# A change to a kernel

A Trainium2 kernel in Tile. Each change is traced through the code before it is run; then its result is given, and at the end why.

## The inputs

From the reference program:

~~~python
D_MODEL = 1024
BATCH = 1
SEQ = 256
DEPTH = 2
N_META = 16
D_CONV = D_MODEL // 2
CONV_WIDTH = 3
D_ATTN = D_MODEL - D_CONV
ATTN_HEAD_DIM = 64
N_ATTN_HEADS = D_ATTN // (2 * ATTN_HEAD_DIM)
QK_W = N_ATTN_HEADS * 2 * ATTN_HEAD_DIM
V_W = N_ATTN_HEADS * 2 * ATTN_HEAD_DIM
D_IN = 3 * D_CONV + 2 * QK_W + V_W
ROPE_THETA = 10000.0
Q_BLOCK = 128
D_FF_DENSE = 2816
N_EXPERTS = 8
TOP_K = 2
D_FF_EXPERT = 3584
N_DENSE_LAYERS = (DEPTH + 1) // 2
N_MOE_LAYERS = DEPTH // 2
LN_EPS = 1e-5
RMS_EPS = 1e-5
DEEPNORM_ALPHA = (2 * DEPTH) ** 0.25
DEEPNORM_BETA = (8 * DEPTH) ** -0.25
kernel_name = 'hybrid_conv_diffattn_deepnorm_moe'
_drawn_inputs = setup_inputs
def setup_inputs(seed: int = 0) -> dict:
    key = jax.random.key(seed)
    ks = jax.random.split(key, 26)
    f32 = jnp.float32
    def nrm(k, shape, s):
        return jax.random.normal(k, shape, f32) * s
    def gain(k, shape):
        return 1.0 + 0.01 * jax.random.normal(k, shape, f32)
    return {
        'x': nrm(ks[0], (BATCH, SEQ, D_MODEL), 1.0),
        'meta_tokens': nrm(ks[1], (N_META, D_MODEL), 1.0),
        'ln_emb_g': gain(ks[2], (D_MODEL,)),
        'ln_emb_b': nrm(ks[3], (D_MODEL,), 0.01),
        'w_in': nrm(ks[4], (DEPTH, D_MODEL, D_IN), D_MODEL ** -0.5),
        'conv_w': nrm(ks[5], (DEPTH, CONV_WIDTH, D_CONV), CONV_WIDTH ** -0.5),
        'lambda_q1': nrm(ks[6], (DEPTH, ATTN_HEAD_DIM), 0.1),
        'lambda_k1': nrm(ks[7], (DEPTH, ATTN_HEAD_DIM), 0.1),
        'lambda_q2': nrm(ks[8], (DEPTH, ATTN_HEAD_DIM), 0.1),
        'lambda_k2': nrm(ks[9], (DEPTH, ATTN_HEAD_DIM), 0.1),
        'subln_g': gain(ks[10], (DEPTH, 2 * ATTN_HEAD_DIM)),
        'w_out': nrm(ks[11], (DEPTH, D_MODEL, D_MODEL), D_MODEL ** -0.5 * DEEPNORM_BETA),
        'ln_mix_g': gain(ks[12], (DEPTH, D_MODEL)),
        'ln_mix_b': nrm(ks[13], (DEPTH, D_MODEL), 0.01),
        'ln_ffn_g': gain(ks[14], (DEPTH, D_MODEL)),
        'ln_ffn_b': nrm(ks[15], (DEPTH, D_MODEL), 0.01),
        'w_gate_dense': nrm(ks[16], (N_DENSE_LAYERS, D_MODEL, D_FF_DENSE), D_MODEL ** -0.5),
        'w_up_dense': nrm(ks[17], (N_DENSE_LAYERS, D_MODEL, D_FF_DENSE), D_MODEL ** -0.5),
        'w_down_dense': nrm(ks[18], (N_DENSE_LAYERS, D_FF_DENSE, D_MODEL), D_FF_DENSE ** -0.5 * DEEPNORM_BETA),
        'w_router': nrm(ks[19], (N_MOE_LAYERS, D_MODEL, N_EXPERTS), D_MODEL ** -0.5),
        'w_gate_moe': nrm(ks[20], (N_MOE_LAYERS, N_EXPERTS, D_MODEL, D_FF_EXPERT), D_MODEL ** -0.5),
        'w_up_moe': nrm(ks[21], (N_MOE_LAYERS, N_EXPERTS, D_MODEL, D_FF_EXPERT), D_MODEL ** -0.5),
        'w_down_moe': nrm(ks[22], (N_MOE_LAYERS, N_EXPERTS, D_FF_EXPERT, D_MODEL), D_FF_EXPERT ** -0.5 * DEEPNORM_BETA),
    }
def setup_inputs(seed=0):
    import zlib
    import numpy as np
    out = dict(_drawn_inputs(seed))
    spreads = {}
    factors = {'ln_emb_g': 2.888,
     'lambda_q2': 4.388,
     'subln_g': 46.884,
     'ln_mix_g': 2.835,
     'ln_mix_b': 2.772,
     'ln_ffn_g': 2.853,
     'ln_ffn_b': 2.758}
    for name, (base, spread) in spreads.items():
        noise = np.random.default_rng([zlib.crc32(name.encode()), seed]).standard_normal(out[name].shape)
        drawn = base * np.exp(spread * noise) if base else spread * noise
        out[name] = __import__('jax').numpy.asarray(drawn.astype(out[name].dtype))
    for name, factor in factors.items():
        out[name] = (out[name] * factor).astype(out[name].dtype)
    return out
~~~

## The kernel

This version passes the check below. Parts that the changes do not touch are left out, as marked.

~~~python
import math
from collections import deque
from contextlib import ExitStack
import numpy as np
import concourse.bass as bass
import concourse.tile as tile
from concourse import mybir
F32 = mybir.dt.float32
F32R = mybir.dt.float32r
BF = mybir.dt.bfloat16
I32 = mybir.dt.int32
U32 = mybir.dt.uint32
AF = mybir.ActivationFunctionType
ALU = mybir.AluOpType
AX = mybir.AxisListType
PSUM = bass.MemoryType.PSUM
P = 128
D = 1024
NK = D // P
NMETA = 16
SEQ = 256
T = NMETA + SEQ
DFF = 2816
NF = DFF // P
NE = 8
DFE = 3584
# ... lines 27 to 33 stand in the diff
LAMBDA_INIT = [0.8 - 0.6 * math.exp(-0.3 * l) for l in range(2)]
C_ID, C_U, C_IOTA, C_PRE = 0, 128, 256, 384
C_COS, C_SIN, C_MASK = 384, 656, 928
C_W = 1056
def _consts():
    c = np.zeros((P, C_W), np.float32)
    p = np.arange(P)
    c[:, C_ID:C_ID + P] = np.eye(P)
    inv = (1.0 / (np.float32(10000.0) ** (np.arange(0, 64, 2, dtype=np.float32) / np.float32(64)))).astype(np.float32)
    ang = (np.arange(T, dtype=np.float32)[None, :] * inv[p % 32][:, None]).astype(np.float32)
    c[:, C_COS:C_COS + T] = np.cos(ang)
    c[:, C_SIN:C_SIN + T] = np.sin(ang) * np.where(p % 64 < 32, -1.0, 1.0)[:, None]
# ... lines 46 to 49 left out
V_EMB, V_MIX, V_FFN, V_CONV, V_SUB, V_FIN = 0, 16, 48, 64, 88, 90
# ... lines 51 to 53 left out
class Norm:
    def __init__(self, c0, g0, last):
        self.c0, self.g0, self.n, self.last, self.pm = c0, g0, T - c0, last, None
class Part:
    def __init__(self, hi, lo):
        self.hi, self.lo = hi, lo
class Weights:
    def __init__(self, nc, pool, nm):
        self.nc, self.pool, self.nm = nc, pool, nm
        self.units, self.split = [], {}
        self.loaded, self.nhi, self.nlo, self.used = 0, 0, 0, 0
        self.free, self.held = deque(), deque()
        self.limit = 1 << 30
        self.grow(pool, "raw", NRAW)
        self.raw = {}
    def add(self, src, a, b, cuts, loads=1):
        self.units.append((src, a, b, loads, cuts))
    def grow(self, pool, tag, n):
        self.free.extend([(pool, tag, n)] * n)
    def pump(self):
        while self.free and self.loaded < min(len(self.units), self.limit):
            self.load()
    def load(self, between=lambda i: None):
        src, a, b, loads, cuts = self.units[self.loaded]
        n, w = a * b, b // loads
        pool, tag, bufs = self.free.popleft()
        t = pool.tile([P, 2048], F32, tag=tag, bufs=bufs, name=self.nm("raw"))
        v, sv = (x.rearrange("p (a b) -> p a b", a=a) for x in (t[:, :n], src))
        for i in range(loads):
            self.nc.sync.dma_start(v[:, :, i * w:(i + 1) * w], sv[:, :, i * w:(i + 1) * w])
            between(i)
        self.raw[self.loaded] = v
        self.held.append((pool, tag, bufs))
# ... lines 87 to 94 stand in the diff
        if u not in self.raw:
            self.pump()
        raw = self.raw[u]
        a, b = raw.shape[1], raw.shape[2]
        if u not in self.split:
            hi = self.pool.tile([P, 2048], F32R, tag="whi", bufs=NSPL, name=self.nm("whi"))
            lo = self.pool.tile([P, 2048], F32R, tag="wlo", bufs=NSPL, name=self.nm("wlo"))
            self.split[u] = [t[:, :a * b].rearrange("p (a b) -> p a b", a=a) for t in (hi, lo)]
        ts = [raw] + self.split[u]
        if half is None:
            return [t.rearrange("p a b -> p (a b)") for t in ts]
        ks, cs = self.units[u][4][half]
        return [t[:, ks, cs] for t in ts]
    def hi(self):
        if self.nhi < self.room():
            raw, hi, lo = self.view(self.nhi // 2, self.nhi % 2)
            self.nc.scalar.activation(hi, raw, AF.Copy)
            self.nhi += 1
    def lo(self):
        if self.nlo < self.nhi:
            raw, hi, lo = self.view(self.nlo // 2, self.nlo % 2)
            self.nc.vector.tensor_tensor(lo, raw, hi.bitcast(F32), ALU.subtract)
            self.nlo += 1
            self.done()
    def done(self):
        if self.nlo % 2 == 0:
            self.free.append(self.held.popleft())
            self.pump()
    def put(self, n):
        for i in range(n):
            self.hi()
            self.lo()
    def fill(self):
        while self.nlo < min(2 * (self.used // 2 + NSPL), 2 * len(self.units)):
# ... lines 129 to 131 left out
            raw, hi, lo = self.view(self.nlo // 2, None)
            self.nc.scalar.activation(hi, raw, AF.Copy)
            self.nc.vector.tensor_tensor(lo, raw, hi.bitcast(F32), ALU.subtract)
# ... lines 135 to 137 left out
    def next(self):
        while self.nlo <= self.used:
            self.hi()
            self.lo()
        raw, hi, lo = self.view(self.used // 2, self.used % 2)
        self.used += 1
        return Part(hi, lo)
def body(tc, h0T, consts, vecs, lamv, w_in, w_out, w_gu, w_dn, w_r, mixgb, w_g, w_u, w_d, out, dbg=None):
    nc = tc.nc
    with ExitStack() as ctx:
        cp = ctx.enter_context(tc.tile_pool(name="cp", bufs=1))
# ... lines 149 to 154 left out
        def nm(s):
            uid[0] += 1
            return f"{s}_{uid[0]}"
        W = Weights(nc, wp, nm)
        cut_col = [(slice(0, NK), slice(0, P)), (slice(0, NK), slice(P, 2 * P))]
        cut_dn = [(slice(0, 6), slice(0, P)), (slice(6, 11), slice(0, P))]
        cut_moe = [(slice(0, 2), slice(0, 512)), (slice(2, 4), slice(0, 512))]
        for l in range(2):
            for i in range(12):
                W.add(w_in[l, i], NK, 256, cut_col, 2 if l == 0 and i == 0 else 1)
            for i in range(4):
                W.add(w_out[l, i], NK, 256, cut_col)
            if l == 0:
                for f in range(NF):
                    W.add(w_gu[f], NK, 256, cut_col)
                for m in range(NK):
                    for i in range(2):
                        W.add(w_dn[m, i], NF // 2, P, cut_dn)
        def moe_units(e, c, what):
            for i in range(2):
                W.add({"g": w_g, "u": w_u, "d": w_d}[what][e, c, i], 4, 512, cut_moe)
        prev = None
        for e in range(NE):
            for c in range(NCH):
# ... lines 179 to 187 left out
        h = cp.tile([P, NK, T], F32, name="h")
# ... lines 189 to 194 left out
        hht, hlt = ([hp.tile([P, NK // 2, T + 2], F32R, name=f"{n}{i}") for i in range(2)] for n in ("hh", "hl"))
# ... lines 196 to 204 left out
        iota = cst[:, C_IOTA:C_IOTA + P]
# ... lines 206 to 208 left out
        nc.vector.memset(ones_d, 1.0 / D)
# ... lines 210 to 215 left out
        def bank(tag="mm", bufs=3):
            return ps.tile([P, 512], F32, tag=tag, bufs=bufs, name=nm("ps"))
        def split(hi, lo, src):
            nc.scalar.activation(hi, src, AF.Copy)
            nc.vector.tensor_tensor(lo, src, hi.bitcast(F32), ALU.subtract)
        def block(o, w, xh, xl, first=True, last=True, k0=0, ks=None, lo_last=False, then=None):
            ka = w.hi.shape[1]
            ks = ks or range(ka)
            for i, k in enumerate(ks):
                nc.tensor.matmul(o, w.hi[:, k], xh(k0 + k), start=first and i == 0, stop=False)
                nc.tensor.matmul(o, w.hi[:, k], xl(k0 + k), start=False, stop=False)
                if not lo_last:
                    nc.tensor.matmul(o, w.lo[:, k], xh(k0 + k), start=False, stop=last and i == ka - 1)
                if then:
                    then(k)
            if lo_last:
                for i, k in enumerate(ks):
                    nc.tensor.matmul(o, w.lo[:, k], xh(k0 + k), start=False, stop=last and i == ka - 1)
        def tmp(tag, bufs=2):
            return pp.tile([P, T], F32, tag=tag, bufs=bufs, name=nm(tag))
        def vcol(c):
            return vec[:, c:c + 1]
        def ln_begin(c0, g0, last=False):
            S = Norm(c0, g0, last)
            S.ssq = tmp("lssq", 1)
            if not last:
                for j in range(2):
                    v = vec[:, g0:g0 + 16].rearrange("p (i j k) -> p j k i", i=2, j=2)[:, j]
                    dh, dl = hht[j][:, :, T:], hlt[j][:, :, T:]
                    nc.scalar.activation(dh, v, AF.Copy)
                    nc.vector.tensor_tensor(dl, v, dh.bitcast(F32), ALU.subtract)
            return S
        def ln_add(S, m, o):
            nc.vector.tensor_tensor(h[:, m, S.c0:], h[:, m, S.c0:], o, ALU.add)
        def ln_m0(S):
            n = S.n
            p = bank("t", 2)
            nc.tensor.matmul(p[:, :n], ones_d, h[:, 0, S.c0:], start=True, stop=True)
            S.m0 = tmp("lm0", 1)
            nc.scalar.activation(S.m0[:, :n], p[:, :n], AF.Copy, scale=float(NK))
        def ln_sub(S, k, eng):
            eng.tensor_tensor(h[:, k, S.c0:], h[:, k, S.c0:], S.m0[:, :S.n], ALU.subtract)
        def ln_split(S, m):
            n, dm = S.n, h[:, m, S.c0:]
            g = vcol(S.g0 + m)
            hi, lo = hh(m)[:, S.c0:T], hl(m)[:, S.c0:T]
            nc.scalar.activation(hi, dm, AF.Copy, scale=g)
            nc.vector.scalar_tensor_tensor(lo, dm, g, hi.bitcast(F32), op0=ALU.mult, op1=ALU.subtract)
        def ln_sq(S, m, eng=nc.gpsimd):
# ... lines 265 to 270 left out
            if m < 7:
                eng.tensor_tensor(S.ssq[:, :n], S.ssq[:, :n], S.sq7[:, :n], ALU.add)
        def ln_sd(S, m, eng=nc.vector):
            n, dm = S.n, h[:, m, S.c0:]
            if m == 2:
                S.sd = tmp("ls", 1)
                eng.tensor_tensor(S.sd[:, :n], h[:, 1, S.c0:], dm, ALU.add)
            elif m > 2:
                eng.tensor_tensor(S.sd[:, :n], S.sd[:, :n], dm, ALU.add)
        def ln_sum(S, k):
            if k == 1:
                S.pm = bank("t", 2)
# ... lines 283 to 288 left out
        def ln_stats(S):
            n = S.n
            pm = S.pm
            if pm is None:
                pm = bank("t", 2)
                nc.tensor.matmul(pm[:, :n], ones_d, S.sd[:, :n], start=True, stop=True)
            pe = bank("t", 2)
# ... lines 296 to 300 left out
            nc.scalar.activation(S.nmu[:, :n], pm[:, :n], AF.Copy, scale=-1.0)
            nc.vector.tensor_tensor(sq[:, :n], pe[:, :n], sq[:, :n], ALU.subtract)
            nc.scalar.activation(sq[:, :n], sq[:, :n], AF.Sqrt, bias=epst)
            nc.vector.reciprocal(S.rs[:, :n], sq[:, :n])
            S.ab = pp.tile([P, NK], F32, tag="ab", bufs=2, name=nm("ab"))
            nc.vector.tensor_scalar(S.ab, vec[:, S.g0 + 8:S.g0 + 16], ALPHA, None, op0=ALU.mult)
        def ln_mean(S, k):
            hk = h[:, k, S.c0:]
            nc.gpsimd.tensor_tensor(hk, hk, S.nmu[:, :S.n], ALU.add)
        def ln_norm(S, k):
            hk = h[:, k, S.c0:]
            nc.vector.scalar_tensor_tensor(hk, hk, vcol(S.g0 + k), S.rs[:, :S.n], op0=ALU.mult, op1=ALU.mult)
        def ln_direct(S, k):
            hk, b = h[:, k, S.c0:], vcol(S.g0 + 8 + k)
            hi, lo = hh(k)[:, S.c0:T], hl(k)[:, S.c0:T]
            nc.scalar.activation(hi, hk, AF.Identity, bias=b)
            nc.vector.scalar_tensor_tensor(lo, hk, b, hi.bitcast(F32), op0=ALU.add, op1=ALU.subtract)
        def ln_resid(S, k):
            hk = h[:, k, S.c0:]
            nc.scalar.activation(hk, hk, AF.Identity, bias=S.ab[:, k:k + 1], scale=ALPHA)
        def ln_apply(S, o, n0, bscale=1.0):
# ... lines 322 to 327 left out
            nc.vector.scalar_tensor_tensor(t[:, :n], S.nmu[:, n0 - S.c0:], c[:, 0:1], o[:, :n], op0=ALU.mult, op1=ALU.add)
# ... lines 329 to 331 left out
        class Slots:
            def __init__(self):
                self.hooks = {}
# ... lines 335 to 339 left out
        def ln_follow(S, Q, func, s0=0):
            Q.at(s0, ln_stats, S)
            Q.at(s0, table, func)
            for k in range(NK):
# ... lines 344 to 355 left out
        warm = bank("o", 1)
# ... lines 357 to 361 left out
        for k in range(8):
# ... lines 363 to 365 left out
            if k in (2, 6):
                W.hi()
        W.lo()
        W.lo()
        for k in range(8):
            ln_sq(S0, k, nc.vector)
            if k in (1, 5):
                W.hi()
            if k in (3, 7):
                W.lo()
# ... lines 376 to 384 left out
        def lambdas():
            p = bank("t", 2)
            nc.tensor.matmul(p[:, 0:4], ones_d[:64], lv[:, 0].rearrange("p a b -> p (a b)"), start=True, stop=True)
            nc.scalar.activation(lexp.rearrange("p a b -> p (a b)"), p[:, 0:4], AF.Exp, scale=float(D))
        def lambda_vals():
            for l in range(2):
                nc.vector.tensor_tensor(nlam[:, l:l + 1], lexp[:, l, 1:2], lexp[:, l, 0:1], ALU.subtract)
                nc.vector.tensor_scalar(nlam[:, l:l + 1], nlam[:, l:l + 1], -LAMBDA_INIT[l], None, op0=ALU.add)
                nc.vector.tensor_scalar(subg[:, l:l + 1], vcol(V_SUB + l), 1.0 - LAMBDA_INIT[l], None, op0=ALU.mult)
        def mixer(l, S, Q, before_out=None):
# ... lines 395 to 397 left out
            with tc.tile_pool(name=f"atz{l}", bufs=1) as zp:
# ... lines 399 to 450 left out
                def v_T(b):
                    vt = vts[b]
                    tp = bank("t", 2)
# ... lines 454 to 503 left out
                def diff(b):
                    ev = es_[b]
                    c = ap.tile([P, 3], F32, tag="cf", bufs=2, name=nm("cf"))
                    for p, ts in ((P, slice(0, 2)), (NMETA, slice(2, 3)))[:2 if l == 0 else 1]:
# ... lines 508 to 510 left out
                    for t, (q0, qn, kn) in enumerate(qt):
                        nc.vector.scalar_tensor_tensor(ev[t][:qn, 0], ev[t][:qn, 1], c[:qn, t:t + 1], ev[t][:qn, 0],
                                                       op0=ALU.mult, op1=ALU.add)
                aTs = {}
                def a_T(b):
                    ev = es_[b]
                    ta, tb = bank("t", 2), bank("t", 2)
# ... lines 518 to 524 left out
                    aT = aTs[b] = ap.tile([P, 656], F32, tag="aT", bufs=1, name=nm("aT"))
                    nc.vector.tensor_copy(aT[:, 400:656], ta[:, 0:256])
                    nc.vector.tensor_copy(aT[:NMETA, 144:272], ta[:NMETA, 256:384])
                    nc.scalar.activation(aT[:, 272:400], tb[:, 0:P], AF.Copy)
                    m0 = P if l == 0 else 144
                    nc.scalar.activation(aT[:NMETA, m0 - P:144], tb[:NMETA, m0:272], AF.Copy)
                def values(b):
                    aT = aTs[b]
                    o = bank("o", 1)
                    es = slice(b * P, (b + 1) * P)
                    x1, x0 = o[:, 0:P], o[:, P:2 * P]
                    nc.tensor.matmul(x1, aT[:NMETA, 144:272], vtok[:NMETA, 0, es], start=True, stop=False)
                    nc.tensor.matmul(x1, aT[:, 400:528], vtok[:, 1, es], start=False, stop=False)
                    nc.tensor.matmul(x1, aT[:, 528:656], vtok[:, 2, es], start=False, stop=True)
                    nc.tensor.matmul(x0, aT[:NMETA, 16:144], vtok[:NMETA, 0, es], start=True, stop=False)
                    nc.tensor.matmul(x0, aT[:, 272:400], vtok[:, 1, es], start=False, stop=True)
                    if l == 0:
                        nc.tensor.matmul(o[:NMETA, 2 * P:3 * P], aT[:NMETA, 0:16], vtok[:NMETA, 0, es], start=True, stop=True)
# ... lines 543 to 546 left out
                    for t, (q0, qn, kn) in enumerate(qt):
                        junk = ap.tile([P, P], F32, tag="jk", bufs=1, name=nm("jk"))
                        nc.scalar.activation(junk[:qn], ov[:qn, t], AF.Square, accum_out=zsq[:qn, b, t:t + 1])
                def head_rstd(b0, b1):
                    for p, ts in ((P, slice(0, 2)), (NMETA, slice(2, 3)))[:2 if l == 0 else 1]:
# ... lines 552 to 554 left out
                        nc.vector.scalar_tensor_tensor(r, zsq[:p, b0:b1, ts], 1.0 / P, r, op0=ALU.mult, op1=ALU.add)
                        nc.scalar.activation(r, r, AF.Sqrt)
                        nc.vector.reciprocal(r, r)
                def head_scale(b):
                    for t, (q0, qn, kn) in enumerate(qt):
                        z, r = zo[:qn, b, t], zrs[:qn, b, t:t + 1]
                        nc.scalar.activation(z, z, AF.Copy, scale=r)
                def head_out(b):
                    tp = bank("t", 2)
                    for t, (q0, qn, kn) in enumerate(qt):
                        nc.tensor.transpose(tp[:, q0:q0 + qn], zo[:qn, b, t], ident[:qn, :qn])
                    z, g = tp[:, c0:T], subg[:, l:l + 1]
                    hi, lo = zh[:, 4 + b, c0:], zl[:, b, c0:]
                    nc.scalar.activation(hi, z, AF.Copy, scale=g)
                    nc.vector.scalar_tensor_tensor(lo, z, g, hi.bitcast(F32), op0=ALU.mult, op1=ALU.subtract)
# ... lines 570 to 589 left out
                for i, (t, b) in enumerate(order):
# ... lines 591 to 593 left out
                    o = bank("s", 2) if l == 0 and i in (3, 4) else bank()
# ... lines 595 to 597 left out
                    def evict(i=i, o=o, n0=n0, t=t, b=b):
                        q = (l == 0 or i > 1) + (i >= NDEF)
                        r = result(i, o, n0, 0.125 if t == "q" else 1.0)
                        if q:
                            W.hi()
                        ev[t](r, b, t)
                        if q:
                            W.lo()
# ... lines 606 to 615 left out
                Sn = ln_begin(c0, V_MIX + 16 * l, last=(l == 1))
                Q = Slots()
                for m in range(NK):
                    w = W.next()
                    o = bank()
                    block(o[:, :nq], w, lambda k: zh[:, k, c0:], lambda k: (zl[:, k - 4] if k > 3 else zc[k])[:, c0:], ks=(4, 5, 0, 1, 6, 7, 2, 3))
# ... lines 622 to 625 left out
        def yield_block(S, Q, m, o):
            if S.last:
# ... lines 628 to 640 left out
        def last_block(S, m, o):
# ... lines 642 to 648 left out
            if m == 0:
                S.lp, S.gw = bank("o", 1), R["gw"]
# ... lines 651 to 663 left out
            if m == 7:
# ... lines 665 to 667 left out
                for j in range(2):
                    for i, t in enumerate((S.ssq, S.sq7)):
                        nc.tensor.matmul(S.lp[:, 32 + 2 * j:34 + 2 * j], t[:, j * P:(j + 1) * P], ones_d[:, 0:2],
                                         start=False, stop=(j == 1 and i == 1))
                R["tq"] = [[bank(), bank()], None]
# ... lines 673 to 675 left out
                R["tq"][1] = t = [bank("s", 2) for j in range(2)]
# ... lines 677 to 686 left out
        gw = R["gw"] = cp.tile([P, NK, 10], F32, name="gw")
        cw = cp.tile([P, 2 * NE], F32, name="cw")
        nmu, rs, nb = (cp.tile([P, 2], F32, name=n) for n in ("nmu2", "rs2", "nb2"))
        lg = cp.tile([P, 2, NE], F32, name="lg")
        ub = cp.tile([P, P], BF, name="ub")
        onb = cp.tile([P, P], BF, name="onb")
        pos = cp.tile([P, 2, NE], F32, name="pos")
        msk = cp.tile([P, 2, NE], BF, name="msk")
# ... lines 695 to 697 left out
        m12 = cp.tile([P, 2, 2, NE], F32, name="m12")
        gate = cp.tile([P, 2, NE], F32, name="gate")
# ... lines 700 to 702 left out
        cnti = cp.tile([P, 1 + NE], I32, name="cnti")
        cntp = cp.tile([P, NE], F32, name="cntp")
        rwx = ExitStack()
        rp = rwx.enter_context(tc.tile_pool(name="rw", bufs=1, side="right"))
        wr = rp.tile([P, NK, NE], F32, name="wr")
        nc.gpsimd.dma_start(wr.rearrange("p k e -> p (k e)"), w_r)
        bw = rp.tile([P, NK, 2 * NE], F32, name="bw")
        def router_consts():
            nc.vector.tensor_copy(ub, cst[:, C_U:C_U + P])
            nc.vector.memset(onb, 1.0)
            for i, o in ((0, bw[:, :, 0:NE]), (1, bw[:, :, NE:])):
                v = vec[:, V_MIX + 16 + 8 * i:V_MIX + 24 + 8 * i]
                nc.vector.tensor_tensor(o, wr, v.rearrange("p (k o) -> p k o", o=1).to_broadcast([P, NK, NE]), ALU.mult)
            nc.vector.tensor_copy(gw[:, :, 0:NE], bw[:, :, 0:NE])
            nc.vector.memset(gw[:, :, NE:], 1.0 / D)
        def router_sums():
            cwp = bank("t", 2)
            for k in range(NK):
                nc.tensor.matmul(cwp[:, :2 * NE], ones_d, bw[:, k, :], start=(k == 0), stop=(k == NK - 1))
            nc.vector.tensor_scalar(cw, cwp[:, :2 * NE], float(D), None, op0=ALU.mult)
# ... lines 723 to 726 left out
        with tc.tile_pool(name="dense", bufs=1) as dp:
# ... lines 728 to 730 left out
            for f in range(NF):
                sg = tmp("lsq")
                for i in range(2):
                    w = W.next()
                    o = bank()
# ... lines 736 to 739 left out
                    def evict(f=f, i=i, o=o, sl=sl, sg=sg):
                        q = (sl > 1) + (sl >= NDEF)
                        t, c = ln_apply(S1, o, 0) if sl < NDEF else (o[:, :T], None)
                        if q:
                            W.hi()
                        if i == 0 and c is None:
                            nc.scalar.activation(sg, t, AF.Silu)
                        elif i == 0:
                            nc.scalar.activation(sg, t, AF.Silu, bias=c)
                        elif c is None:
                            nc.vector.tensor_tensor(sg, sg, t, ALU.mult)
                        else:
                            nc.vector.scalar_tensor_tensor(sg, t, c, sg, op0=ALU.add, op1=ALU.mult)
                        if i == 1:
                            split(ah[:, f, :], al[:, f, :], sg)
                        if q:
                            W.lo()
# ... lines 757 to 762 left out
            for m in range(NK):
                o = bank()
                f = 0
                for i in range(4):
                    w = W.next()
                    block(o[:, :T], w, lambda k: ah[:, k, :], lambda k: al[:, k, :], i == 0, i == 3, f)
                    f += w.hi.shape[1]
# ... lines 770 to 776 left out
        def prefetch():
            hhx.close()
            W.pf = ctx.enter_context(tc.tile_pool(name="pf", bufs=1, side="right"))
            W.grow(W.pf, "pf", NPF)
# ... lines 781 to 788 left out
        nc.vector.tensor_tensor(rs, ex2, nb, ALU.subtract)
        nc.scalar.activation(rs, rs, AF.Sqrt, bias=epst)
        nc.vector.reciprocal(rs, rs)
        nc.vector.tensor_tensor(nb, nmu, rs, ALU.mult)
        for j in range(2):
            nc.vector.scalar_tensor_tensor(lg[:, j], cw[:, 0:NE], nmu[:, j:j + 1], st4[:, j, 0:NE],
                                           op0=ALU.mult, op1=ALU.add)
            nc.vector.scalar_tensor_tensor(lg[:, j], lg[:, j], rs[:, j:j + 1], cw[:, NE:],
                                           op0=ALU.mult, op1=ALU.add)
        for j in range(2):
            nc.vector.max(mx8[:, j], lg[:, j])
            nc.vector.max_index(ix8[:, j], mx8[:, j], lg[:, j])
        nc.vector.tensor_scalar(idx, ix8[:, :, 0:2], 1.0, None, op0=ALU.add)
        nc.vector.tensor_tensor(m12, iota[:, 0:NE].rearrange("p (a b e) -> p a b e", a=1, b=1).to_broadcast([P, 2, 2, NE]),
                                idx.rearrange("p a (b e) -> p a b e", e=1).to_broadcast([P, 2, 2, NE]), ALU.is_equal)
# ... lines 804 to 810 stand in the diff
                nc.sync.dma_start(gb[i][n], bass.AP(tensor=mixgb.tensor, offset=mixgb.offset + i * D + n * 512,
                                                      ap=[[0, P], [1, 512]]))
        acc = h.rearrange("p k t -> p (k t)")[:, 0:2 * D].rearrange("p (j d) -> p j d", j=2)
        for q in range(2):
            for j in range(2):
                nc.scalar.activation(ht[:, j, q * 512:(q + 1) * 512], R["tq"][q][j], AF.Identity,
                                     scale=rs[:, j:j + 1], bias=nb[:, j:j + 1])
        rk = bank("o", 1)
        nc.tensor.matmul(rk[:, 0:NE], ub, msk[:, 0], start=True, stop=True)
        nc.tensor.matmul(rk[:, NE:2 * NE], onb, msk[:, 0], start=True, stop=False)
        nc.tensor.matmul(rk[:, NE:2 * NE], ub, msk[:, 1], start=False, stop=True)
        nc.tensor.matmul(rk[:, 2 * NE:3 * NE], onb, msk[:, 0], start=True, stop=False)
        nc.tensor.matmul(rk[:, 2 * NE:3 * NE], onb, msk[:, 1], start=False, stop=True)
        nc.vector.scalar_tensor_tensor(pos.rearrange("p a b -> p (a b)"), rk[:, 0:2 * NE], 1.0,
                                       msk.rearrange("p a b -> p (a b)"), op0=ALU.add, op1=ALU.mult)
# ... lines 826 to 855 stand in the diff
            nc.vector.tensor_scalar(wts[:, :, 0], ex, 1.0, None, op0=ALU.add)
            nc.vector.reciprocal(wts[:, :, 0], wts[:, :, 0])
            nc.vector.tensor_tensor(wts[:, :, 1], ex, wts[:, :, 0], ALU.mult)
            for j in range(2):
                nc.vector.tensor_scalar(gate[:, j], m12[:, j, 0], wts[:, j, 0:1], None, op0=ALU.mult)
                nc.vector.scalar_tensor_tensor(gate[:, j], m12[:, j, 1], wts[:, j, 1:2], gate[:, j],
                                               op0=ALU.mult, op1=ALU.add)
        def wmm(o, xh, xl, whi, wlo, first, last):
            nc.tensor.matmul(o, xh, whi, start=first, stop=False)
            nc.tensor.matmul(o, xh, wlo, start=False, stop=False)
# ... lines 866 to 875 stand in the diff
                scatter(*pend.pop(0))
            W.fill()
        def act_T(act):
            tp = bank("t", 2)
            for f in range(4):
                nc.tensor.transpose(tp[:, f * P:(f + 1) * P], act[:, f * P:(f + 1) * P], ident)
            aTh = mp.tile([P, 512], F32R, tag="aT", bufs=4, name=nm("aTh"))
            aTl = mp.tile([P, 512], F32R, tag="aT", bufs=4, name=nm("aTl"))
            split(aTh, aTl, tp)
            return aTh, aTl
        def down_part(y, c, aT, n, p, then=None):
            w = W.next()
            for i in range(2):
                f = 2 * p + i
                fs = slice(f * P, (f + 1) * P)
                wmm(y[n], aT[0][:, fs], aT[1][:, fs], w.hi[:, i], w.lo[:, i],
                    c == 0 and f == 0, c == NCH - 1 and f == 3)
            if then:
                then()
            W.fill()
        def ysplit(y, n):
            yh = mp.tile([P, 512], F32R, tag="aT", bufs=4, name=nm("yh"))
            yl = mp.tile([P, 512], F32R, tag="aT", bufs=4, name=nm("yl"))
            split(yh, yl, y[n])
            return yh, yl
        def final_rows(i, n):
            t = bank("t", 2)
            for k in range(4):
                v = V_FIN + 8 * i + 4 * n + k
                nc.tensor.matmul(t[:, k * P:(k + 1) * P], vec[:, v:v + 1].to_broadcast([P, P]), ident,
                                 start=True, stop=True)
            nc.scalar.activation(finb[:, i, n * 512:(n + 1) * 512], t, AF.Copy)
# ... lines 908 to 914 stand in the diff
            nc.vector.scalar_tensor_tensor(a, o, gate[:, j, e:e + 1], a, op0=ALU.mult, op1=ALU.add)
        st = mp.tile([P, 2, 2, 6], F32, name="st")
        mv = mp.tile([P, 2, 2], F32, name="mv")
        rf, nmr = ([mp.tile([P, 1], F32, name=f"{n}{j}") for j in range(2)] for n in ("rf", "nmr"))
        def rstd(j):
            r = rf[j]
            nc.vector.bn_aggr(mv[:, j], st[:, j])
            nc.scalar.activation(r, mv[:, j, 1:2], AF.Sqrt, bias=epst)
        def final_scale(j):
            r = rf[j]
            nc.vector.reciprocal(r, r)
# ... lines 926 to 937 stand in the diff
                        if i == 0:
# ... lines 939 to 945 stand in the diff
                end = e == NE - 1 and c == NCH - 1
                og = bank()
                pact, act = act, mp.tile([P, 512], F32, tag="act", bufs=2, name=nm("act"))
                def silu():
                    nc.scalar.activation(act, og, AF.Silu)
# ... lines 951 to 962 stand in the diff
                    aT = act_T(pact)
                    pe, pc = prev
                    if pc == 0:
                        y[pe] = [bank("s", 2) for n in range(2)]
# ... lines 967 to 982 stand in the diff
                if end:
                    for n in range(2):
                        for p in range(2):
                            down_part(y[pe], pc, aT, n, p)
                        if n == 0:
                            aT2 = act_T(act)
                    for p in range(2):
                        down_part(y[e], c, aT2, 0, p)
                    ys = ysplit(y[e], 0)
                    down_part(y[e], c, aT2, 1, 0)
# ... lines 993 to 999 stand in the diff
                                stats(j, 1)
                                if j == 0:
                                    rstd(0)
                                    for q in ((0, 1), (1, 0), (1, 1)):
                                        final_rows(*q)
                            if n == j == 1:
                                final_scale(0)
                        if n == 0:
                            down_part(y[e], c, aT2, 1, 1)
                            stats(0, 0)
                            ys = ysplit(y[e], 1)
                            final_rows(0, 0)
                            stats(1, 0)
# ... lines 1013 to 1019 stand in the diff
                prev = (e, c)
                if e == 0 and c == 3:
                    gates()
                if e == 0 and c == 0:
                    residual()
                    gather_T(0)
# ... lines 1026 to 1032 stand in the diff
            sel = mp.tile([P, 2, P], F32, tag="sel", bufs=1, name=nm("osel"))
            for j in range(2):
                p2 = mp.tile([P, 1], F32, tag="p2", bufs=2, name=nm("p2"))
                nc.vector.tensor_scalar(p2, pos[:, j, e:e + 1], -float(P), None, op0=ALU.add)
                nc.vector.tensor_scalar(sel[:, j, :], iota, p2, None, op0=ALU.is_equal)
# ... lines 1038 to 1047 stand in the diff
                nc.tensor.transpose(tp[:, j * P:(j + 1) * P], sel[:, j, :], ident)
            nc.vector.tensor_copy(so.rearrange("p j t -> p (j t)"), tp[:, :2 * P])
            def raw(src):
                r = W.pf.tile([P, 2048], F32, tag="pf", bufs=NPF, name=nm("oraw"))
                nc.sync.dma_start(r, src)
                return r.rearrange("p (a b) -> p a b", a=4)
            yo = [bank("s", 2) for n in range(2)]
            for c in range(NCH):
                ogu = []
                for src in (w_g, w_u):
                    o = bank()
                    for kh in range(2):
                        r = raw(src[e, c, kh])
                        for k in range(4):
                            kk = kh * 4 + k
                            nc.tensor.matmul(o, xo[:, kk], r[:, k], start=(kk == 0), stop=(kk == NK - 1))
                    ogu.append(o)
                act = mp.tile([P, 512], F32, tag="act", bufs=2, name=nm("oact"))
                nc.scalar.activation(act, ogu[0], AF.Silu)
                nc.vector.tensor_tensor(act, act, ogu[1], ALU.mult)
                tp = bank("t", 2)
                for f in range(4):
                    nc.tensor.transpose(tp[:, f * P:(f + 1) * P], act[:, f * P:(f + 1) * P], ident)
                aT = mp.tile([P, 512], F32, tag="aT", bufs=4, name=nm("oaT"))
                nc.vector.tensor_copy(aT, tp)
                for n in range(2):
                    r = raw(w_d[e, c, n])
                    for f in range(4):
                        nc.tensor.matmul(yo[n], aT[:, f * P:(f + 1) * P], r[:, f],
                                         start=(c == 0 and f == 0), stop=(c == NCH - 1 and f == 3))
            for n in range(2):
                ys = mp.tile([P, 512], F32, tag="aT", bufs=4, name=nm("oys"))
                nc.vector.tensor_copy(ys, yo[n])
                for j in range(2):
                    o = bank("o", 1)
                    nc.tensor.matmul(o, so[:, j, :], ys, start=True, stop=True)
                    a = acc[:, j, n * 512:(n + 1) * 512]
                    nc.vector.scalar_tensor_tensor(a, o, gate[:, j, e:e + 1], a, op0=ALU.mult, op1=ALU.add)
        big = nc.values_load(cnti[0:1, 0:1], min_val=0, max_val=SEQ)
        with tc.If(big > P):
            for e in range(NE):
# ... lines 1089 to 1098 left out
        fp = slice(WD, D)
        for j in range(2):
            nc.scalar.activation(acc[:, j, fp], acc[:, j, fp], AF.Identity, scale=rf[j], bias=nmr[j])
            for i in range(2):
                nc.gpsimd.tensor_tensor(acc[:, j, fp], acc[:, j, fp], finb[:, i, fp], ALU.mult if i == 0 else ALU.add)
            for fs in (slice(0, WD // 2), slice(WD // 2, WD)):
                a = acc[:, j, fs]
                nc.vector.scalar_tensor_tensor(a, a, mv[:, j, 0:1], finb[:, 0, fs], op0=ALU.subtract, op1=ALU.mult)
                nc.vector.scalar_tensor_tensor(a, a, rf[j], finb[:, 1, fs], op0=ALU.mult, op1=ALU.add)
# ... lines 1108 to 1110 left out
        for j in range(2):
            nc.scalar.dma_start(out[0, j * P:(j + 1) * P, fp], acc[:, j, fp])
_OUT = (1, SEQ, D)
def layout(inp):
# ... lines 1115 to 1123 left out
    v = [c.reshape(NK, P).T for c in cols]
# ... lines 1125 to 1128 left out
    v += [f(n)[1].reshape(NK, P).T for n in ("ln_ffn_g", "ln_ffn_b")]
# ... lines 1130 to 1132 left out
    w = f("w_in").reshape(2, NK, P, 24, P).transpose(0, 3, 2, 1, 4)
    blocks = ["bchqkv".index(t) * 4 + b for t, b in IN_ORDER]
    a["w_in"] = C(w[:, blocks].reshape(2, 12, 2, P, NK, P).transpose(0, 1, 3, 4, 2, 5)).reshape(2, 12, P, 2048)
    a["w_out"] = C(f("w_out").reshape(2, NK, P, 4, 256).transpose(0, 3, 2, 1, 4)).reshape(2, 4, P, 2048)
    g = f("w_gate_dense")[0].reshape(NK, P, NF, 1, P)
    u = f("w_up_dense")[0].reshape(NK, P, NF, 1, P)
    a["w_gu"] = C(np.concatenate([g, u], axis=3).transpose(2, 1, 0, 3, 4)).reshape(NF, P, 2048)
    a["w_dn"] = C(f("w_down_dense")[0].reshape(2, NF // 2, P, NK, P).transpose(3, 0, 2, 1, 4)).reshape(
        NK, 2, P, NF // 2 * P)
    a["w_r"] = C(f("w_router")[0].reshape(NK, P, NE).transpose(1, 0, 2)).reshape(P, NK * NE)
    a["mixgb"] = C(np.stack([f("ln_mix_g")[1], f("ln_mix_b")[1]])).reshape(2048)
    for n, s in (("w_g", "w_gate_moe"), ("w_u", "w_up_moe")):
        a[n] = C(f(s)[0].reshape(NE, 2, 4, P, NCH, 512).transpose(0, 4, 1, 3, 2, 5)).reshape(NE, NCH, 2, P, 2048)
    a["w_d"] = C(f("w_down_moe")[0].reshape(NE, NCH, 4, P, 2, 512).transpose(0, 1, 4, 3, 2, 5)).reshape(
        NE, NCH, 2, P, 2048)
    return a
def build(arrays, dbg=0):
# ... lines 1150 to 1155 left out
    if dbg:
        args["dbg"] = nc.dram_tensor("dbg", (dbg, D, T), F32, kind="ExternalOutput").ap()
# ... lines 1158 to 1166 left out
~~~

## The check

Each version is built for the chip and then run in the instruction-level simulator with its race detector on. The run must end, and the outputs must be finite and agree with the reference within bounds. A version can fail by a data race, a semaphore race, a deadlock, NaN or inf, wrong values, a read of memory that it has not written, or a refusal by the build. The simulator fills memory that was never written with NaN and refuses most reads of bytes that still belong to an earlier tile. Tile gives a tile its slot at its first write; tiles of one tag take their slots in the order in which the code first writes them, while other ready work may be reordered; a deadlock over slots is found when the kernel is built.

## Change 1, to the kernel above

~~~diff
--- before.py
+++ after.py
@@ -27,7 +27,7 @@
 NCH = DFE // 512
 NRAW = 6
 NSPL = 4
-NPF = 6
+NPF = 4
 ALPHA = 4.0 ** 0.25
 EPS = 1e-5
 NEG = -1e30
@@ -87,8 +87,8 @@
         self.loaded += 1
     def take(self):
         assert self.loaded == len(self.units)
-        self.free.remove((self.pool, "raw", NRAW))
-        return self.pool.tile([P, 2048], F32, tag="raw", bufs=NRAW, name=self.nm("slot"))
+        pool, tag, bufs = self.free.popleft()
+        return pool.tile([P, 2048], F32, tag=tag, bufs=bufs, name=self.nm("slot"))
     def room(self):
         return min(2 * (self.used // 2 + NSPL), self.used + 2 * NSPL - 1, 2 * len(self.units))
     def view(self, u, half):
@@ -804,7 +804,7 @@
         nc.vector.tensor_tensor(msk, m12[:, :, 0], m12[:, :, 1], ALU.add)
         nc.vector.tensor_tensor(ex, mx8[:, :, 1], mx8[:, :, 0], ALU.subtract)
         mp = ctx.enter_context(tc.tile_pool(name="moe", bufs=1))
-        ht = mp.tile([P, 2, D], F32, name="ht")
+        ht = mp.tile([P, 2 * D], F32, tag="ht", bufs=1, name="ht").rearrange("p (j d) -> p j d", j=2)
         gb = [[mp.tile([P, 512], F32, tag="aT", bufs=4, name=nm("gb")) for n in range(2)] for i in range(2)]
         for i in range(2):
             for n in range(2):
@@ -826,30 +826,62 @@
         nc.vector.tensor_copy(cntp, rk[:, 2 * NE:3 * NE])
         G = {}
         table(AF.Silu)
-        def gather_sel(e):
+        groups = ((0,), (1, 2), (3, 4), (5, 6), (7,))
+        group = {g[0]: g for g in groups}
+        class Expert:
+            def __init__(self, sel, xg, hi, lo):
+                self.sel, self.xg, self.hi, self.lo = sel, xg, slice(hi * P, hi * P + P), slice(lo * P, lo * P + P)
+            def x(self, k):
+                return self.xg[k][:, self.hi], self.xg[k][:, self.lo]
+        def gather_first():
             sel = mp.tile([P, 2, P], F32, tag="sel", bufs=1, name=nm("sel"))
             for j in range(2):
-                nc.vector.tensor_scalar(sel[:, j], iota, pos[:, j, e:e + 1], None, op0=ALU.is_equal)
-            G[e] = (sel, [None] * NK)
-        def gather_k(e, k):
-            sel, xg = G[e][:2]
-            tp = bank("s", 2) if e == 0 and k % 4 > 1 else bank("t", 2)
+                nc.vector.tensor_scalar(sel[:, j], iota, pos[:, j, 0:1], None, op0=ALU.is_equal)
+            G[0] = Expert(sel, [None] * NK, 0, 1)
+        def gather_sel(e):
+            n = len(group[e])
+            sel = mp.tile([P, 2, n * P], F32R, tag="selg", bufs=1, name=nm("sel"))
+            xg = [None] * NK
+            for i, ee in enumerate(group[e]):
+                for j in range(2):
+                    nc.vector.tensor_scalar(sel[:, j, i * P:(i + 1) * P], iota, pos[:, j, ee:ee + 1], None, op0=ALU.is_equal)
+                G[ee] = Expert(sel[:, :, i * P:(i + 1) * P].bitcast(F32), xg, i, n + i)
+            G["sel"] = sel
+        def tokens_split():
+            x = acc.rearrange("p j d -> p (j d)")
+            xth = mp.tile([P, 2 * D], F32R, name="xth")
+            xtl = mp.tile([P, 2 * D], F32R, tag="ht", bufs=1, name="xtl")
+            nc.scalar.activation(xth, x, AF.Copy)
+            nc.vector.tensor_tensor(xtl, x, xth.bitcast(F32), ALU.subtract)
+            nc.scalar.activation(x, x, AF.Copy, scale=ALPHA)
+            G["x"] = [t.rearrange("p (j d) -> p j d", j=2) for t in (xth, xtl)]
+        def gather_group(e, k):
+            sel, n = G["sel"], len(group[e]) * P
+            tp = bank("t", 2)
+            for i, t in enumerate(G["x"]):
+                for j in range(2):
+                    nc.tensor.matmul(tp[:, i * n:(i + 1) * n], t[:, j, k * P:(k + 1) * P], sel[:, j], start=j == 0, stop=j == 1)
+            x = G[e].xg[k] = mp.tile([P, 4 * P], F32R, tag=f"xg{k}", bufs=1, name=nm("xg"))
+            nc.scalar.activation(x[:, 0:2 * n], tp[:, 0:2 * n], AF.Copy)
+        def gather_k(k):
+            sel, xg = G[0].sel, G[0].xg
+            tp = bank("s", 2) if k % 4 > 1 else bank("t", 2)
             for j in range(2):
                 nc.tensor.matmul(tp[:, 0:P], ht[:, j, k * P:(k + 1) * P], sel[:, j], start=(j == 0), stop=(j == 1))
             g, bb = vcol(V_MIX + 16 + k), vcol(V_MIX + 24 + k)
             x = mp.tile([P, P], F32, tag="gx", bufs=2, name=nm("gx"))
-            xg[k] = mp.tile([P, 2, P], F32R, tag=f"xg{k}", bufs=1, name=nm("xg"))
-            nc.scalar.activation(xg[k][:, 0], tp[:, 0:P], AF.Identity, scale=g, bias=bb)
+            xg[k] = mp.tile([P, 4 * P], F32R, tag=f"xg{k}", bufs=1, name=nm("xg"))
+            nc.scalar.activation(xg[k][:, 0:P], tp[:, 0:P], AF.Identity, scale=g, bias=bb)
             nc.vector.tensor_scalar(x, tp[:, 0:P], g, bb, op0=ALU.mult, op1=ALU.add)
-            nc.gpsimd.tensor_tensor(xg[k][:, 1], x, xg[k][:, 0].bitcast(F32), ALU.subtract)
+            nc.gpsimd.tensor_tensor(xg[k][:, P:2 * P], x, xg[k][:, 0:P].bitcast(F32), ALU.subtract)
         def gather_T(e):
-            sel, xg = G[e][:2]
+            sel = G[e].sel
             selT = mp.tile([P, 2, P], F32R, tag="selT", bufs=2, name=nm("selT"))
             tp = bank("t", 2)
             for j in range(2):
                 nc.tensor.transpose(tp[:, j * P:(j + 1) * P], sel[:, j], ident)
             nc.vector.tensor_copy(selT.rearrange("p j t -> p (j t)"), tp[:, 0:2 * P])
-            G[e] = (sel, xg, selT)
+            G[e].selT = selT
         def gates():
             nc.scalar.activation(ex, ex, AF.Exp)
             table(AF.Silu)
@@ -866,10 +898,10 @@
             nc.tensor.matmul(o, xl, whi, start=False, stop=last)
         def gu_part(o, e, p, sc=False, then=None):
             w = W.next()
-            xg = G[e][1]
             for k in range(2):
                 kk = 2 * p + k
-                wmm(o, xg[kk][:, 0], xg[kk][:, 1], w.hi[:, k], w.lo[:, k], kk == 0, kk == NK - 1)
+                xh, xl = G[e].x(kk)
+                wmm(o, xh, xl, w.hi[:, k], w.lo[:, k], kk == 0, kk == NK - 1)
             if then:
                 then()
             if sc and pend:
@@ -908,7 +940,7 @@
         def scatter(e, n, yh, yl, j):
             o = bank("o", 1)
             for i, t in enumerate((yh, yl)):
-                nc.tensor.matmul(o, G[e][2][:, j], t, start=i == 0, stop=i == 1)
+                nc.tensor.matmul(o, G[e].selT[:, j], t, start=i == 0, stop=i == 1)
             scatter_add(e, n, j, o)
         def scatter_add(e, n, j, o):
             a = acc[:, j, n * 512:(n + 1) * 512]
@@ -926,12 +958,11 @@
             nc.vector.scalar_tensor_tensor(nmr[j], mv[:, j, 0:1], -1.0, r, op0=ALU.mult, op1=ALU.mult)
         def stats(j, n):
             nc.vector.bn_stats(st[:, j, n], acc[:, j, n * 512:(n + 1) * 512])
-        gather_sel(0)
+        gather_first()
         def residual():
             for i in range(2):
                 for n in range(2):
                     t = gb[i][n]
-                    nc.gpsimd.tensor_scalar(t, t, ALPHA, None, op0=ALU.mult)
                     for j in range(2):
                         ns = slice(n * 512, (n + 1) * 512)
                         a = acc[:, j, ns]
@@ -939,7 +970,6 @@
                             nc.gpsimd.tensor_tensor(a, ht[:, j, ns], t, ALU.mult)
                         else:
                             nc.gpsimd.tensor_tensor(a, a, t, ALU.add)
-        ahead = ((0,), (1,), (2, 3), (4,), (5,), (6,), (7,), ())
         prev, y, pend, act = None, {}, [], None
         for e in range(NE):
             for c in range(NCH):
@@ -951,12 +981,12 @@
                 def on_gate(p):
                     if e == 0 and c == 0 and p < 2:
                         for k in (4 + 2 * p, 5 + 2 * p):
-                            gather_k(0, k)
+                            gather_k(k)
                     if p == 3:
                         silu()
                 if e == 0 and c == 0:
                     for k in range(4):
-                        gather_k(0, k)
+                        gather_k(k)
                 for p in range(4):
                     gu_part(og, e, p, p % 2, lambda: on_gate(p))
                 if prev:
@@ -967,16 +997,17 @@
                 ou = bank()
                 def times():
                     nc.vector.tensor_tensor(act, act, ou, ALU.mult)
-                last = c == NCH - 1 and e < NE - 1
+                last = c == NCH - 1 and e + 1 in group
                 def then(p):
                     if p == 3:
                         times()
                     if last:
-                        for k in ahead[p]:
-                            gather_k(e + 1, k)
+                        gather_group(e + 1, p)
                 for p in range(4):
                     gu_part(ou, e, p, p % 2, lambda: then(p))
-                    if p == 3 and e < NE - 1 and c == 2:
+                    if p == 3 and e == 0 and c == 2:
+                        tokens_split()
+                    if p == 3 and e + 1 in group and c == 3:
                         gather_sel(e + 1)
                     if p == 3 and e < NE - 1 and c == 4:
                         gather_T(e + 1)
@@ -993,7 +1024,7 @@
                     for n in range(2):
                         o = [bank(), bank("o", 1)]
                         for i, j in ((0, 0), (0, 1), (1, 0), (1, 1)):
-                            nc.tensor.matmul(o[j], G[e][2][:, j], ys[i], start=i == 0, stop=i == 1)
+                            nc.tensor.matmul(o[j], G[e].selT[:, j], ys[i], start=i == 0, stop=i == 1)
                         for j in range(2):
                             scatter_add(e, n, j, o[j])
                             if n == 1:
@@ -1013,7 +1044,7 @@
                 elif prev:
                     for n in range(2):
                         for p in range(2):
-                            down_part(y[pe], pc, aT, n, p, (lambda: [gather_k(e + 1, k) for k in ahead[4 + 2 * n + p]]) if last else None)
+                            down_part(y[pe], pc, aT, n, p, (lambda: gather_group(e + 1, 4 + 2 * n + p)) if last else None)
                         if pc == NCH - 1:
                             ysp = ysplit(y[pe], n)
                             pend += [(pe, n) + ysp + (j,) for j in range(2)]
@@ -1026,7 +1057,7 @@
                     nc.vector.tensor_copy(cnti[:, 1:], cntp)
                     nc.vector.tensor_reduce(cnt, cntp, AX.X, ALU.max)
                     nc.vector.tensor_copy(cnti[:, 0:1], cnt)
-                if e == NE - 1 and c == NCH - 3:
+                if e == NE - 1 and c == NCH - 2:
                     finb = W.take()[:, 0:2 * D].rearrange("p (a d) -> p a d", a=2)
                     xo = W.take()[:, 0:D].rearrange("p (k t) -> p k t", k=NK)
         def overflow(e):
@@ -1038,10 +1069,11 @@
             for k in range(NK):
                 tp = bank("t", 2)
                 ks = slice(k * P, (k + 1) * P)
-                for j in range(2):
-                    nc.tensor.matmul(tp[:, :P], ht[:, j, ks], sel[:, j], start=(j == 0), stop=(j == 1))
-                nc.vector.tensor_scalar(xo[:, k], tp[:, :P], vcol(V_MIX + 16 + k), vcol(V_MIX + 24 + k),
-                                        op0=ALU.mult, op1=ALU.add)
+                for i, t in enumerate(G["x"]):
+                    for j in range(2):
+                        nc.tensor.matmul(tp[:, :P], t[:, j, ks].bitcast(F32), sel[:, j],
+                                         start=i == j == 0, stop=i == j == 1)
+                nc.vector.tensor_copy(xo[:, k], tp[:, :P])
             so = mp.tile([P, 2, P], F32, tag="selT", bufs=2, name=nm("oselT"))
             tp = bank("t", 2)
             for j in range(2):
~~~

### Trace

1. Hunks in order.
 - `NPF` 6→4: "pf" slots.
 - `take()` pops the head of `free` instead of removing a "raw" token.
 - `ht` becomes a flat tile of tag "ht", viewed `p j d`.
 - `Expert`, `gather_first`, `tokens_split` and `gather_group` are added and `gather_sel` is rewritten for groups; `gather_k` is now for expert 0 only; `gather_T` stores `selT` on the object. Tags "selg", "xth", "ht" and `xg{k}` (512 columns); PSUM tag "t".
 - `gu_part` reads `G[e].x(kk)`; `scatter` and the end block read `G[e].selT`.
 - `residual` loses the ALPHA multiply; `ahead` goes.
 - Calls move: `tokens_split` at e=0, c=2; `gather_sel` at c=3; `gather_group` at c=6; `take` at `NCH - 2`.
 - `overflow` gathers from `G["x"]`.

2. Space. `xth` adds 2048×4 = 8192 bytes a partition. Eight `xg{k}` grow from 256 to 512 columns: 8×1024 = 8192. "selg" is at most 2×256×4 = 2048. `xtl` shares the slot of `ht`. Two "pf" slots leave: 2×8192 = 16384. The net is +2048 bytes. The full total stands partly in unprinted lines and cannot be formed; a small doubt remains. PSUM tags stay mm 3, t 2, s 2, o 1, which is 8 banks, the count the Trainium skill's PSUM page gives.

3. `take()`. `DFE // 512` gives 7 chunks, so the calls come at e=7, c=5. Is everything loaded by then? Units still unused: gate and up of c=6 (4), down of c=5 (2), down of c=6 (2), so 8. `fill` runs up to `self.used // 2 + NSPL`, which leaves about 4 unsplit. Ten slots (6+4) hold 4 and leave 6 tokens; even with all 8 unsplit, 2 tokens remain. The assert holds, with the unprinted unit order taken as that of use.

4. What if `finb` or `xo` takes a "pf" slot? `raw(src)` in `overflow` then has at least 2 of 4 slots, and each raw tile is released after its own matmuls, so the rotation moves. `finb` is first written in `final_rows` in the end iteration, after every load has been written, and its token says one earlier tile of that tag has been split. No cycle over slots.

5. `residual` and `tokens_split`. Before: gb was scaled by ALPHA, so acc = ALPHA·(ht·g+b). Now acc = ht·g+b, written by GpSimd after e=0, c=0. At e=0, c=2, p=3, `nc.scalar.activation(xth, x, AF.Copy)` reads acc, VectorE forms `xtl`, then ACT scales acc by ALPHA in place. Can a scatter reach acc between? The first `pend` entries arise when pc=6, at e=1, c=0. So scaling precedes every `scatter_add`, and Tile's tracked dependences order the in-place write behind the subtract.

6. `xtl` in the slot of `ht`. Readers of `ht`: `gather_k` for k=0..7 in c=0, and `residual` with i=0. All are traced before c=2. `overflow` now reads `G["x"]` instead. The first write of `xtl` can wait for those accessors and none of them waits on it. It closes.

7. `gather_sel(e+1)`. Groups start at 0, 1, 3, 5, 7, so it runs at e=0, 2, 4, 6. At e=0, c=3 it writes both 128-column halves for both j, so 2×256 columns, all written. `gather_T(1)` reads the first half at e=0, c=4; `gather_T(2)` reads the second at e=1, c=4. The next "selg" tile is written at e=2, c=3, after the group's last read. For group (7,) the tile is 2×128 wide and filled. The bitcast view to F32 keeps the 4-byte size, so the transpose against `ident` has matching dtypes.

8. `gather_group` layout. With two experts n=256: i=0 writes columns 0:256 from `xth`, i=1 writes 256:512 from `xtl`, one whole 2 KiB bank. Expert position i reads hi at `i*P` and lo at `(2+i)*P`: 0 and 256, then 128 and 384. With one expert n=128: hi 0:128, lo 128:256; the copy covers `0:2 * n` = 256 columns. Expert 0 uses 0 and 1, matching `gather_k`. No unwritten column is read.

9. Accumulation flags: does the second `start` harm the first half? The PSUM page says `first_mm` clears the bits of the whole bank but not its data. The i=0 group has finished both its matmuls by then, and the i=1 group uses disjoint columns. Its second matmul finds bits set by its own first one. The sums hold.

10. Values. `sel` is 0/1 and each column picks at most one token, so the product carries the already rounded hi and lo parts. hi+lo is the same split formerly made after the gather. ACT reads PSUM and writes SBUF, which is allowed; DVE writes `sel` in SBUF.

11. `xg{k}` with bufs=1: is a tile replaced while the old expert still needs it? At c=6 the gate parts are finished. Up part p reads kk=2p and 2p+1, then `then(p)` gathers k=p. p=0: xg0, read just before. p=1: xg1, read in part 0. p=2 and p=3: xg2 and xg3, read in part 1. k=4..7 come in the down parts (`4 + 2 * n + p` = 4,5,6,7), after all up parts. For e=1, 3, 5 `last` is false, and the second expert reads the list shared with the first. For e=7, `e + 1 in group` is false, so the end branch gathers nothing.

12. "t" banks with bufs=2: each gather tile needs two or four matmuls and one ACT copy, in `gather_k` also one VectorE read. That copy waits only for those matmuls and for old `xg` reads earlier on TensorE. No waiting loop appears.

13. `selT`: `gather_T(0)` runs after c=0, and later ones at c=4 of the preceding expert. Two slots hold e and e+1; scatters of e−1 leave `pend` in the early chunks. `G[e].selT` is set before `scatter` reads it. The printed uses of `G` all follow the new form.

14. `overflow`: `i == j == 0` is true only for the first matmul and `i == j == 1` only for the last of four, so one group sums hi and lo. Both operands are F32 (bitcast and the "sel" tile). `xo` receives gain and bias already, so the plain copy is right.

15. Weighing. The riskiest new access is the overwriting of `xg{k}` at c=6, closed by up part p having read index p or higher before `gather_group(e + 1, p)`. No certain fault was found; the remaining doubt is the 2 KiB growth and the unprinted lines. The forecast is a pass.

Verdict before the run: it passes the check (chance of passing: 86 in 100).

### Result

The version deadlocked.

~~~text
DeadlockException: Deadlock detected!
Tile slot_2143_12817 (needed by I-13023, BassTileConditionalBlock from kernel.py::1119) is waiting for a slot of tag 'pf' of pool 'pf' (bufs=4); only 1 of that tag's slots is held (by slot_2142_12816), but this control-flow block can't start until as many are free as its body uses.
If the tiles on a line above must be live at the same time, raise bufs= for their tag or give some of them another tag.
  line 1196, in kernel: nc = build(arrays)
  line 1190, in build: with tile.TileContext(nc) as tc:
~~~

## Trying a fix

The message names two `nm("slot")` tiles, which only `take()` makes: `slot_2142_12816` is `finb`, `slot_2143_12817` is `xo`. Both popped a "pf" token. `finb` is written before the block at 1119, `tc.If(big > P)`, and read after it, so it holds 1 of 4 slots throughout. The body first writes `xo` and rotates `raw(src)` through the same tag; it cannot start until as many slots are free as it uses, while `finb` is released only after it. Step 4 counted rotation inside the body, not this entry condition. The changed `self.free.popleft()` set it off. Both tiles must come from "raw", of which the body then takes only `xo`; moving `finb` alone would leave `xo` competing with the rotation.

~~~diff
--- before.py
+++ after.py
@@ -88,6 +88,6 @@
     def take(self):
         assert self.loaded == len(self.units)
-        pool, tag, bufs = self.free.popleft()
-        return pool.tile([P, 2048], F32, tag=tag, bufs=bufs, name=self.nm("slot"))
+        self.free.remove((self.pool, "raw", NRAW))
+        return self.pool.tile([P, 2048], F32, tag="raw", bufs=NRAW, name=self.nm("slot"))
     def room(self):
         return min(2 * (self.used // 2 + NSPL), self.used + 2 * NSPL - 1, 2 * len(self.units))
~~~

With `finb` and `xo` in "raw", all four "pf" slots can be free when the block starts. The new risk is `remove` finding no "raw" token. After e=7, c=5, 8 units are unused and `fill` has split 4 of them, so 4 of 10 tokens are held and 6 are free. At most 4 are "pf", which leaves at least 2 "raw". Space is unchanged. A second fault hidden behind the build's deadlock remains possible. Chance of passing: 88 in 100.

The patched version passed the check.

The passing run confirms that the deadlock over slots is gone; it was not a run on a chip. The patch cures the fault for the check and gives up only `take()` accepting any token; `NPF = 4` and the later call stay. "Both tiles must come from "raw"" is not proven: no run moved `finb` alone. The forecast's "6 are free" leans on left-out lines of `fill`.

## Why change 1 failed

The message gives the deciding rule: the block "can't start until as many are free as its body uses". A tile written before the block, not used in it and read after it by work that cannot be reordered ahead of the block cannot give its slot back in between, so a body that uses every slot of that tag never starts. Before the change, `self.free.remove((self.pool, "raw", NRAW))` kept such tiles in a tag that the helper `raw` never allocates. The smaller `NPF` alone is not the fault.

On a chip. The build stops while the instructions are being ordered, so no program exists and nothing reaches a chip.

The trace in hindsight. Step 4 went wrong. It asked the right question, "What if `finb` or `xo` takes a "pf" slot?", and answered that `raw(src)` "has at least 2 of 4 slots" and "the rotation moves". That treats the body of the `If` as ordinary code taking slots one by one. It was never checked how slots are granted to a conditional block, nor how long `finb` lives.

The printed code shows the `If` between the write in `final_rows` and the read in `finb[:, i, fp]`, and `raw` allocating in loops over `NCH`. The `If` being scheduled as one discrete unit should have raised the question of whether its slots are needed at entry.

Step 3's recount, 8 units unused, about 4 unsplit and 6 tokens free, only shows that a token exists, not that its tag is safe to hold. Step 15 ranked the `xg{k}` reuse above the slot question. The patched version keeps that reuse and passes.

To carry over. When a change lets a long-lived tile take a slot of another tag, check whether a control-flow block between that tile's write and its last read allocates from the same tag. By the message, the block needs as many free slots as its body uses before it starts, so where the body uses every slot of the tag, one slot held across it by a tile that the body does not use is enough for a deadlock.
